# Two-layer transformer trunk with four attention branches and a feed-forward block

A Trainium2 kernel in Tile, and a series of changes to it. Each change is traced through the code, then its result is given.

`layer` registers weight jobs for each of two layers, and `run` walks them: each job's weights come in by DMA three jobs ahead, and `split` divides them into a rounded part on ScalarE and a remainder on VectorE. `mm3` then multiplies three pairs of parts on TensorE into PSUM. Other work (norms, rotary embedding, transposes, attention units, gates) is attached with `at` and `fat` to a quarter of a job and is emitted after that quarter's matmuls. Tiles come from tagged pools with fixed slot counts, such as 16 `t4` slots in SBUF and eight PSUM banks shared by `mm`, `s`, `tp` and `o`. Tile derives the semaphores from the order of accesses in the code, and `behind` adds extra ordering on one engine.

## The inputs

The reference program's inputs, by name, type and shape:

~~~text
x: float32 [1, 256, 1024]
norm1_g: float32 [2, 1024]
w_in: float32 [2, 1024, 12544]
qk_g: float32 [2, 4, 2, 64]
lam: float32 [2, 4, 64]
subln_g: float32 [2, 128]
rpb: float32 [2, 8, 15, 31]
w_branch: float32 [2, 4, 512, 1024]
w_out: float32 [2, 1024, 1024]
norm2_g: float32 [2, 1024]
w_up: float32 [2, 1024, 5632]
conv_w: float32 [2, 3, 5632]
conv_b: float32 [2, 5632]
w_down: float32 [2, 2816, 1024]
~~~

## The kernel

This version passes the check below. Parts that the changes do not touch are left out, as marked.

~~~python
import math
from contextlib import ExitStack
import numpy as np
import concourse.bass as bass
import concourse.tile as tile
from concourse import mybir
from concourse.masks import make_identity
F32 = mybir.dt.float32
F32R = mybir.dt.float32r
AF = mybir.ActivationFunctionType
ALU = mybir.AluOpType
AX = mybir.AxisListType
DM = 1024
S = 256
DEPTH = 2
HD = 64
DFF = 2816
N_IN = 12544
EPS = 1e-6
BIG = 1e30
AQ, AK, AV, BQ, BKV, CQ, CK, CV, DQ, DK, DV, GATES = (
    0, 512, 1024, 1536, 2048, 2304, 3840, 5376, 6912, 7424, 7936, 8448)
MA, MB, MC, MD = range(4)
LOAD_AHEAD = 3
def constants():
# ... lines 26 to 28 left out
    def angles(pos, dim):
        inv = np.float32(10000.0) ** (-(np.arange(0, dim, 2, dtype=np.float32) / np.float32(dim)))
        return (pos.astype(np.float32)[..., None] * inv.astype(np.float32)).astype(np.float32)
    def half_split(a):
        c, s = np.cos(a), np.sin(a)
        return np.concatenate([c, c], -1), np.concatenate([-s, s], -1)
# ... lines 35 to 55 left out
    return np.concatenate([rope.reshape(128, -1), maskd.reshape(128, -1), perm], 1), maskc
def half(a, t):
    return a[..., t * 128:(t + 1) * 128]
def four(p):
    return p.rearrange("p (k n) -> p k n", k=4)
ORDER = "qD kB kD qB kA vD qA vA gD0 kC1 kC0 qC1 bD0 gD1 vC0 qC0 qC2 bD1 kC2 vC1 vC2 gB0 bB0 gB1 bB1 gA0 bA0 gA1 bA1 gC0 bC0 gC1 bC1"
UNITS = {MD: (11, 0.85), MB: (9.75, 1.1), MA: (22.75, 1.1), MC: (37.5, 0.8)}
class Trunk:
    def __init__(self, tc, ctx, d):
        self.tc, self.nc, self.d = tc, tc.nc, d
        pool = lambda name, bufs, **kw: ctx.enter_context(tc.tile_pool(name=name, bufs=bufs, **kw))
        self.cp = pool("consts", 1)
        self.wp = pool("weights", 5)
        self.ap = pool("acts", 1)
        self.tp = pool("temps", 2)
        self.pp = pool("psum", 1, space=bass.MemoryType.PSUM)
        self.n = 0
        self.pairs = set()
        self.hold = {}
        self.late = set()
        self.jobs = []
        self.sched = {}
    def name(self, s):
        self.n += 1
        return f"{s}_{self.n}"
    def sb(self, pool, tag, shape, dt=F32, bufs=None):
        kw = {} if bufs is None else {"bufs": bufs}
        return pool.tile(shape, dt, tag=tag, name=self.name(tag), **kw)
    def t4(self, shape, dt=F32):
        return self.sb(self.ap, "t4", shape, dt, bufs=16)
    def ps(self, tag, shape=(128, 512)):
        bufs = {"mm": 4, "s": 1, "tp": 2, "o": 1}[tag]
        return self.pp.tile(list(shape), F32, tag=tag, name=self.name(tag), bufs=bufs)
    def small(self, tag, cols, bufs=4):
        return self.sb(self.tp, "sm_" + tag, [128, cols], F32, bufs=bufs)
    def setup(self):
        nc, d = self.nc, self.d
        self.x = self.cp.tile([128, 2, DM], F32, tag="x", name="x")
        self.ident = self.cp.tile([128, 128], F32, tag="ident", name="ident")
        make_identity(nc, self.ident)
        self.mhalf = self.cp.tile([128, 8], F32, tag="mhalf", name="mhalf")
        nc.gpsimd.memset(self.mhalf, -0.5)
        self.cst = self.cp.tile([128, 704], F32, tag="cst", name="cst")
        self.maskc = self.cp.tile([128, 2, 384], F32, tag="maskc", name="maskc")
        self.rope = self.cst[:, :512].rearrange("p (m c t d) -> p m c t d", m=2, c=2, t=2)
        self.maskd = self.cst[:, 512:576].rearrange("p (t k) -> p t k", t=2)
        self.perm = self.cst[:, 576:]
        self.hTh = self.cp.tile([128, 8, S], F32R, tag="hTh", name="hTh")
        self.hTl = self.cp.tile([128, 8, S], F32R, tag="hTl", name="hTl")
        self.tab = self.cp.tile([128, 3, 2, 2, 2, 64], F32, tag="tab", name="tab")
        self.dtab = self.cp.tile([128, 64], F32, tag="dtab", name="dtab")
        self.cwT = self.cp.tile([128, 4, 44], F32, tag="cwT", name="cwT")
    def late_setup(self):
        nc, d = self.nc, self.d
        nc.sync.dma_start(self.cst, d["cst"])
        nc.sync.dma_start(self.maskc, d["maskc"])
    def dram(self, name, offset, ap):
        t = self.d[name]
        return bass.AP(t.tensor, offset, ap)
    def rows(self, name, u, c0, n):
        return self.dram(name, u * DM + c0, [[4 * DM, 16], [64 * DM, 4], [1, n]])
    def load_g(self, l, which):
        g = self.t4([128, DM])
        self.nc.sync.dma_start(g, self.dram(which, l * DM, [[0, 128], [1, DM]]))
        return g
    def rsqrt_mean(self, dst, ss, n):
        nc = self.nc
        nc.gpsimd.tensor_scalar(dst, ss, EPS, None, op0=ALU.add)
        nc.gpsimd.tensor_tensor(dst, dst, self.mhalf[:, :n], ALU.pow)
    def prologue(self, l):
        nc = self.nc
        qkg = self.sb(self.tp, "qn", [128, 512], F32, bufs=3).rearrange("p (m k d) -> p m k d", m=4, k=2)
        nc.sync.dma_start(qkg, self.dram("qk_g", l * 512, [[0, 128], [1, 512]]))
        lam = self.sb(self.tp, "t2", [128, 512], F32, bufs=1)[:, :256].rearrange("p (a d) -> p a d", a=4)
        nc.sync.dma_start(lam, self.dram("lam", l * 256, [[0, 128], [1, 256]]))
        self.sg = self.sb(self.cp, "sg", [128, 1], F32, bufs=2)
# ... lines 132 to 159 left out
    def bias_loads(self, l):
        self.braw = []
        for t in range(2):
            raw = self.t4([128, 8, 125])
            for s in range(2):
                cb = 2 * t + s
                off = l * 3720 + 124 + min(max(16 * cb - 8, 0), 32) - 16 * cb
                for r in range(4):
                    self.nc.sync.dma_start(raw[64 * s + 16 * r:64 * s + 16 * r + 16],
                                           self.dram("rpb", off + 31 * r, [[1, 16], [465, 8], [1, 125]]))
            self.braw.append(raw)
    def neigh_bias(self, slots=None):
        self.G = self.sb(self.ap, "G", [128, 2048], F32, bufs=1)
        self.dbias = self.G.rearrange("p (t h k) -> p t h k", t=2, h=8)
        for i in range(4):
            t, h = i // 2, 4 * (i % 2)
            p = self.ps(("s", "tp", "tp", "o")[i])
            self.nc.tensor.matmul(p[:, :500], self.perm, self.braw[t][:, h:h + 4, :], start=True, stop=True)
            if slots is None:
                self.bias_out(p, t, h)
            else:
                self.at(slots + i, 2, lambda p=p, t=t, h=h: self.bias_out(p, t, h, (self.last_split,)))
    def bias_out(self, p, t, h, after=None):
        base, mb = p[:], self.maskd[:, t, :]
        mk = bass.AP(mb.tensor, mb.offset, [mb.ap[0], (0, 4), (4, 8), (1, 4)])
        for j in range(4):
            rows = bass.AP(base.tensor, base.offset + 125 * j, [base.ap[0], (31, 4), (4, 8), (1, 4)])
            out = self.dbias[:, t, h + j, :].rearrange("p (u c r) -> p r c u", u=4, c=8)
            with self.behind(after):
                self.nc.vector.tensor_tensor(out, mk, rows, ALU.subtract)
    def conv_params(self, l):
        nc = self.nc
        raw = self.t4([44, 4, 128])
        nc.sync.dma_start(raw[:, 0:3, :], self.dram("conv_w", l * 3 * 2 * DFF, [[128, 44], [2 * DFF, 3], [1, 128]]))
        nc.sync.dma_start(raw[:, 3, :], self.dram("conv_b", l * 2 * DFF, [[128, 44], [1, 128]]))
        self.cwraw = raw
    def conv_transpose(self):
        p = self.ps("tp")
        for j in range(4):
            self.nc.tensor.transpose(p[:, j * 44:(j + 1) * 44], self.cwraw[:, j, :], self.ident[:44, :44])
        self.nc.vector.tensor_copy(self.cwT, p[:, :176].rearrange("p (j c) -> p j c", j=4))
    def add_jobs(self, *jobs):
        self.jobs.extend(jobs)
    def load(self, j):
        if j >= len(self.jobs):
            return
        job = self.jobs[j]
        job["w"] = self.sb(self.wp, "w", [128, 2048], F32, bufs=3)
        for dst, src in job["src"](job["w"][:]):
            self.nc.sync.dma_start(dst, src)
    def split(self, i):
        j, c = divmod(i, 2)
        if j >= len(self.jobs):
            return
        job = self.jobs[j]
        hi = self.sb(self.wp, "hi", [128, 1024], F32R, bufs=5)
        lo = self.sb(self.wp, "lo", [128, 1024], F32R, bufs=5)
        w = job["w"][:, c * 1024:(c + 1) * 1024]
        self.nc.scalar.copy(hi, w)
        self.last_split = self.nc.vector.tensor_tensor(lo, w, hi[:].bitcast(F32), ALU.subtract).ins
        job.setdefault("hl", []).append((hi, lo))
    def at(self, j, q, fn):
        self.sched.setdefault((j, q), []).append(fn)
    def fat(self, s, fn):
        j = math.floor(s)
        self.at(j, int((s - j) * 4), fn)
    def run(self):
        for j in range(1, LOAD_AHEAD):
            self.load(j)
        for i in range(3):
            self.split(i)
        for j, job in enumerate(self.jobs):
            first, second = j in self.pairs, j - 1 in self.pairs
            self.load(j + LOAD_AHEAD)
            if not second:
                self.split(2 * j + 3)
            for fn in self.sched.get((j, -1), []):
                fn()
            for q in range(4):
                src, sq = job, q
                if first:
                    src, sq = self.jobs[j + q // 2], q % 2
                elif second:
                    src, sq = self.jobs[j - 1 + q // 2], 2 + q % 2
                src["mm"](src["hl"], sq)
                if q == 1 and j not in self.late:
                    with self.behind(self.hold.get((j, 0))):
                        self.split(2 * j + (3 if second else 4))
                for fn in self.sched.get((j, q), []):
                    fn()
            if second:
                with self.behind(self.hold.get((j, 1))):
                    if j in self.late:
                        self.split(2 * j + 3)
                    self.split(2 * j + 4)
    def behind(self, last):
        stack = ExitStack()
        for i in last or ():
            stack.enter_context(self.tc.issue_after(i))
        return stack
    def mm3(self, out, xh, xl, wh, wl, first, last, stationary_w=False):
        mm = self.nc.tensor.matmul
        if stationary_w:
            mm(out, wh, xh, start=first, stop=False)
            mm(out, wl, xh, start=False, stop=False)
            mm(out, wh, xl, start=False, stop=last)
        else:
            mm(out, xh, wh, start=first, stop=False)
            mm(out, xh, wl, start=False, stop=False)
            mm(out, xl, wh, start=False, stop=last)
    def tok_block(self, src, xs, kt0, nkt, tot, out, cols, tile_major=False, local=False):
        steps = [(k, t) for k in range(nkt) for t in range(2)]
        if tile_major:
            steps = [(k, t) for t in range(2) for k in range(nkt)]
        per = len(steps) // 4
        nh = nkt // 2
        def mm(hl, q):
            xh, xl = xs()
            o = out()
            hv, lv = ([hl[h][i].rearrange("p (k n) -> p k n", k=nh) for h in range(len(hl))] for i in range(2))
            todo = steps[q * per:(q + 1) * per]
            if tile_major and isinstance(o[1], tuple) and q >= 2:
                todo = [(k, 1) for k in range(nkt)]
            for k, t in todo:
                kt = kt0 + k
                kx = k if local else kt
                h, lo = hv[k // nh], lv[k // nh]
                parts = [(o[t], 0, cols)] if not isinstance(o[t], tuple) else [(o[t][i], i * cols // 2, cols // 2) for i in range(2)]
                if tile_major and len(parts) == 2:
                    parts = [parts[q - 2]]
                for p, c0, cn in parts:
                    self.mm3(p[:, :cn], half(xh[:, kx, :], t), half(xl[:, kx, :], t), h[:, k % nh, c0:c0 + cn], lo[:, k % nh, c0:c0 + cn], kt == 0, kt == tot - 1)
        return {"src": src, "mm": mm}
    def wsrc(self, name, base, ld, row0, nkt, col0, cols):
        def src(w):
            return [(w.rearrange("p (k n) -> p k n", k=nkt),
                     self.dram(name, base + row0 * ld + col0, [[ld, 128], [128 * ld, nkt], [1, cols]]))]
        return src
    def in_block(self, l, col0, tile_major=False):
        cell = {}
        def out():
            if "o" not in cell:
                cell["o"] = [self.ps("mm"), self.ps("mm")]
            return cell["o"]
        xs = lambda: (self.hTh, self.hTl)
        for h in range(2):
            self.add_jobs(self.tok_block(self.wsrc("w_in", l * DM * N_IN, N_IN, h * 512, 4, col0, 512),
                                         xs, h * 4, 4, 8, out, 512, tile_major=tile_major))
        return cell
    def norm_vec(self, t, g, ss, n):
        nc = self.nc
        rs = self.small("nr", 1)
        nc.vector.tensor_scalar(rs, ss[:, 0:1], ss[:, 1:2], EPS, op0=ALU.add, op1=ALU.add)
        if n == 3:
            nc.vector.tensor_tensor(rs, rs, ss[:, 2:3], ALU.add)
        nc.gpsimd.tensor_tensor(rs, rs, self.mhalf[:, :1], ALU.pow)
        xn = self.t4([128, DM])
        for i in range(2):
            s = slice(i * 512, (i + 1) * 512)
            nc.vector.scalar_tensor_tensor(xn[:, s], self.x[:, t, s], rs[:, 0:1], g[i] if isinstance(g, list) else g[:, s], op0=ALU.mult, op1=ALU.mult)
        return xn
    def norm_tr(self, t, xn, by_token=False):
        for i in range(2):
            p = self.ps("mm")
            for k in range(4):
                self.last_tr = self.nc.tensor.transpose(p[:, k * 128:(k + 1) * 128], xn[:, i * 512 + k * 128:i * 512 + (k + 1) * 128], self.ident).ins
            hl = [a[:, i * 4:i * 4 + 4, :] for a in (self.hTh, self.hTl)]
            if not by_token:
                last = self.evac_split([(four(p), *(half(a, t) for a in hl))])
                continue
            pv = p.rearrange("p (k u c r) -> p u k c r", k=4, u=2, c=16)
            tv = [a.rearrange("p k (r c u) -> p u k c r", r=4, c=16) for a in hl]
            last = self.evac_split([(pv[:, u], tv[0][:, 2 * t + u], tv[1][:, 2 * t + u]) for u in range(2)])
        return last
    def evac_split(self, parts, scale=None):
        nc = self.nc
        for p, h, lo in parts:
            i0 = nc.scalar.copy(h, p) if scale is None else nc.scalar.activation(h, p, AF.Copy, scale=scale)
        for p, h, lo in parts:
            if scale is None:
                i1 = nc.vector.tensor_tensor(lo, p, h.bitcast(F32), ALU.subtract)
            else:
                i1 = nc.vector.scalar_tensor_tensor(lo, p, scale, h.bitcast(F32), op0=ALU.mult, op1=ALU.subtract)
        return i0.ins, i1.ins
    def sumsq(self, t, cols, ss, i, vector=False):
        junk = self.sb(self.tp, "sq", [128, 512], F32, bufs=1)
        if vector:
            xs = self.x[:, t, cols]
            self.nc.vector.tensor_tensor_reduce(junk[:, :cols.stop - cols.start], xs, xs, 1.0 / DM, 0.0, ALU.mult, ALU.add, ss[:, i:i + 1])
            return
        self.nc.scalar.activation(junk[:, :cols.stop - cols.start], self.x[:, t, cols], AF.Square, scale=1.0 / 32.0,
                                  accum_out=ss[:, i:i + 1])
    def qk_vec(self, p, t, m, k, nh, res):
        nc = self.nc
        w = nh * 64
        sq = self.sb(self.tp, "sq", [128, 512], F32, bufs=1)
        nc.scalar.activation(sq[:, :w], p[:, :w], AF.Square, scale=0.125)
        rs = self.small("qr", 8)
        hv = lambda a: a.rearrange("p (h d) -> p h d", d=64)
        nc.vector.tensor_reduce(rs[:, :nh], hv(sq[:, :w]), AX.X, ALU.add)
        self.rsqrt_mean(rs[:, :nh], rs[:, :nh], nh)
        qn = self.sb(self.tp, "qn", [128, 512], F32, bufs=3)
        nc.vector.tensor_tensor(hv(qn[:, :w]), hv(p[:, :w]), rs[:, :nh].unsqueeze(2).to_broadcast([128, nh, 64]), ALU.mult)
        if m == MD:
            if k == 1:
                nc.vector.tensor_tensor(hv(qn[:, :w]), hv(qn[:, :w]),
                                        self.dtab.unsqueeze(1).to_broadcast([128, nh, 64]), ALU.mult)
        else:
            t2 = self.sb(self.tp, "t2", [128, 512], F32, bufs=1)
            hw = 16 if m == MB else 32
            rv = lambda a: a.rearrange("p (h b w) -> p h b w", b=2, w=hw)
            tv = lambda a: a.rearrange("p (a b w) -> p a b w", b=2, w=hw)
            na = 64 // (2 * hw)
            for a in range(na):
                for b in range(2):
                    o = t2[:, :w].rearrange("p (h a b w) -> p h a b w", a=na, b=2, w=hw)[:, :, a, b, :]
                    i = qn[:, :w].rearrange("p (h a b w) -> p h a b w", a=na, b=2, w=hw)[:, :, a, 1 - b, :]
                    sv = tv(self.tab[:, m, k, 1, t, :])[:, a, b, :]
                    nc.vector.tensor_tensor(o, i, sv.unsqueeze(1).to_broadcast([128, nh, hw]), ALU.mult)
            nc.vector.tensor_tensor(hv(qn[:, :w]), hv(qn[:, :w]),
                                    self.tab[:, m, k, 0, t, :].unsqueeze(1).to_broadcast([128, nh, 64]), ALU.mult)
            nc.vector.tensor_tensor(qn[:, :w], qn[:, :w], t2[:, :w], ALU.add)
        res[t] = qn
    def head_transpose(self, qn):
        p = self.ps("tp")
        for i in range(4):
            self.nc.tensor.transpose(p[:, i * 128:(i + 1) * 128], qn[:, i * 128:(i + 1) * 128], self.ident)
        return p
    def qk_transpose(self, res, t, dst, m, k):
        nc = self.nc
        qn = res[t]
        if m == MB and k == 1:
            p = self.ps("tp")
            dup = self.sb(self.tp, "t2", [128, 512], F32, bufs=1)
            src = qn[:, :128].rearrange("p (g d) -> p g d", g=2).unsqueeze(2).to_broadcast([128, 2, 2, 64])
            nc.vector.tensor_copy(dup[:, :256].rearrange("p (g r d) -> p g r d", g=2, r=2), src)
            for i in range(2):
                nc.tensor.transpose(p[:, i * 128:(i + 1) * 128], dup[:, i * 128:(i + 1) * 128], self.ident)
            self.evac_split([(p[:, :256].rearrange("p (k n) -> p k n", k=2), half(dst[:, 0], t), half(dst[:, 1], t))])
            return
        p = self.head_transpose(qn)
        if m == MD and k == 0:
            src = p.rearrange("p (k u c j) -> p u k c j", k=4, u=2, c=4)
            out = dst.rearrange("p k (c u j) -> p u k c j", c=4, u=4)
            for u in range(2):
                nc.scalar.copy(out[:, 2 * t + u], src[:, u])
            return
        nc.scalar.copy(dst[:, :, t * 128:(t + 1) * 128], p.rearrange("p (k n) -> p k n", k=4))
    def unit(self, u):
        return {"S": lambda: self.score(u), "T": lambda: self.transp(u), "V": lambda: self.pv(u)}
    def dense_score(self, out, st, h, t):
        mm = self.nc.tensor.matmul
        q = half(st["qs"][h % 2][:, h // 2], t)
        if "ks" not in st:
            for i in range(2):
                mm(out, q, st["kT"][0][:, i, h // 4, :], start=i == 0, stop=i == 1)
            return
        r = slice(64 * (h % 2), 64 * (h % 2) + 64)
        mm(out, q, st["ks"][h % 2][:, h // 2, :], start=True, stop=False)
        mm(out, q[r], st["ks"][2][r, h // 2, :], start=False, stop=True)
    def score(self, u):
        nc = self.nc
        m, t = u["m"], u["t"]
        st = u["st"]
        p = self.ps("s")
        e = self.sb(self.tp, "e", [128, 512], F32, bufs=3)
        u["e"] = e
        if "sums" not in st:
            st["sums"] = {}
        if t not in st["sums"]:
            st["sums"][t] = self.small("sums", 8)
        sums = st["sums"][t]
        if m == MC:
            h = u["h"]
            pr, r = h // 2, slice(64 * (h % 2), 64 * (h % 2) + 64)
            self.dense_score(p[:, :256], st, h, t)
            for b in range(2):
                bs = slice(t * 128 + 64 * b, t * 128 + 64 * b + 64)
                for g in (1, 2):
                    c0 = 256 + 64 * ((g - 1) if b == 0 else (2 - g))
                    nc.tensor.matmul(p[64 * b:64 * b + 64, c0:c0 + 64], st["qT"][g][r, pr, bs], st["kT"][g][r, pr, bs], start=True, stop=True)
            mn = self.small("mn", 4)
            nc.vector.tensor_tensor_reduce(e[:, :384], p[:, :384], self.maskc[:, t, :], 1.0, 3e38, ALU.add, ALU.min, mn[:, 0:1])
            nc.scalar.activation(e[:, :384], e[:, :384], AF.Exp, scale=-1.0, bias=mn[:, 0:1], accum_out=sums[:, h:h + 1])
            return
        if m == MD:
            mn = self.small("mn", 4)
            heads = [2 * i + u["k"] for i in range(4)]
            r = slice(64 * u["k"], 64 * u["k"] + 64)
            for i, h in enumerate(heads):
                kv = st["kT"][0][r, h // 2, :].rearrange("p (u x) -> p u x", u=4)
                for s in range(2):
                    cb = 2 * t + s
                    c0 = min(max(16 * cb - 8, 0), 32)
                    nc.tensor.matmul(p[64 * s:64 * s + 64, i * 128:(i + 1) * 128], st["qT"][0][r, h // 2, 64 * cb:64 * cb + 64],
                                     kv[:, :, c0:c0 + 32], start=True, stop=True)
            for i, h in enumerate(heads):
                s = slice(i * 128, (i + 1) * 128)
                nc.vector.tensor_tensor_reduce(e[:, s], p[:, s], self.dbias[:, t, h, :], 1.0, 3e38, ALU.add, ALU.min, mn[:, i:i + 1])
                nc.scalar.activation(e[:, s], e[:, s], AF.Exp, scale=-1.0, bias=mn[:, i:i + 1], accum_out=sums[:, h:h + 1])
# ... lines 460 to 568 left out
    def o_tiles(self, st):
        if "oT" not in st:
            st["oT"] = [self.t4([128, 4, S], F32R) for i in range(2)]
        return st["oT"]
    def o_over_q(self, st, o, pairs, t0, n):
        st["oT"] = st["qs"]
        oh, ol = (a[:, pairs, t0:t0 + n] for a in st["oT"])
        ov = o.rearrange("p (a i q) -> p a i q", a=2, q=n)
        self.evac_split([(ov[:64, a], oh[64 * a:64 * a + 64], ol[64 * a:64 * a + 64]) for a in range(2)])
    def o_transpose(self, st, m, t):
# ... lines 579 to 585 left out
        if m == MD:
            pv = p.rearrange("p (k s u j) -> p s k u j", k=4, s=2, u=4)
            v = lambda a: a.rearrange("p k (u t s j) -> p t s k u j", u=4, t=2, s=2)[:, t]
            self.evac_split([(pv[:, s], v(oh)[:, s], v(ol)[:, s]) for s in range(2)])
        else:
            self.evac_split([(four(p), half(oh, t), half(ol, t))], scale=st["scale"][:, 0:1] if m == MA else None)
    def layer(self, l):
        nc = self.nc
        base = len(self.jobs)
        J = lambda s: base + s
        if not hasattr(self, "neglam_l"):
            self.neglam_l, self.sg_l = {}, {}
        def start():
            if l == 0:
                self.late_setup()
                self.bias_loads(0)
            self.prologue(l)
            if l == 0:
                self.neigh_bias()
            self.neglam_l[l] = self.neglam
            self.sg_l[l] = self.sg
        stt = [{"qT": {}, "kT": {}, "v": []} for _ in range(4)]
        slot = [0]
        def qk(m, k, c, col0, tile_major=False):
# ... lines 610 to 613 left out
            def vec(t):
                self.qk_vec(cell["o"][t], t, m, k, 8, res)
            def tr(t):
                T = stt[m]["kT" if k else "qT"]
                if t == 0:
                    T[c] = self.t4([128, 4, S])
                self.qk_transpose(res, t, T[c], m, k)
            def tr_q(t):
                if t == 0:
                    stt[m]["qs"] = [self.t4([128, 4, S], F32R) for i in range(2)]
                p = self.head_transpose(res[t])
                self.evac_split([(four(p[64 * i:64 * i + 64]), half(a[64 * i:64 * i + 64], t), half(a[64 - 64 * i:128 - 64 * i], t))
                                 for i, a in enumerate(stt[m]["qs"])])
            def tr_k(t):
                if t == 0:
                    stt[m]["ks"] = [self.t4([128, 4, S], F32R) for i in range(3)]
                p = self.head_transpose(res[t])
                lo = stt[m]["ks"][2]
                for i in range(2):
                    r = slice(64 * i, 64 * i + 64)
                    hi = stt[m]["ks"][i]
                    for j in range(2):
                        nc.scalar.copy(half(hi[64 * j:64 * j + 64], t), four(p[r]))
                    nc.vector.tensor_tensor(half(lo[r], t), four(p[r]), half(hi[r], t).bitcast(F32), ALU.subtract)
            f = tr if m == MD or c else (tr_k if k else tr_q)
            self.at(J(e), 3, lambda: vec(0))
            self.at(J(e), 3, lambda: vec(1))
            self.at(J(e + 2), 0, lambda: f(0))
            self.at(J(e + 2), 2, lambda: f(1))
        def vblock(m, col0, g=0):
            cell = self.in_block(l, col0)
            slot[0] += 2
            e = slot[0] - 1
            def ev():
                v = stt[m]["v"]
                if g == 0:
                    v.append(self.t4([128, 2, 512]))
                elif g == 1:
                    v.extend([self.t4([128, 2, 512]), self.t4([128, 2, 512])])
                for t in range(2):
                    o = cell["o"][t]
# ... lines 655 to 657 left out
                    for b in range(2):
                        r = slice(64 * b, 64 * b + 64)
                        w = r if g == 1 else slice(64 - 64 * b, 128 - 64 * b)
                        nc.scalar.copy(v[1 + b][w, t, :], o[r])
            def windows():
                v = stt[MD]["v"]
                for i in range(2):
                    v.append(self.t4([128, 2, 512]))
                for cb in range(4):
                    c0 = min(max(16 * cb - 8, 0), 32)
                    for u in range(4):
                        nc.sync.dma_start(v[1 + cb // 2][32 * u:32 * u + 32, cb % 2, :],
                                          v[0][64 * (u % 2) + c0:64 * (u % 2) + c0 + 32, u // 2, :])
            self.at(J(e), 3, ev)
            if m == MD:
                self.at(J(e + 1), 1, windows)
        def bkv():
            cell = {}
            def out():
                if "o" not in cell:
                    cell["o"] = [self.ps("mm"), self.ps("mm")]
                return cell["o"]
            self.add_jobs(self.tok_block(self.wsrc("w_in", l * DM * N_IN, N_IN, 0, 8, BKV, 256),
                                         lambda: (self.hTh, self.hTl), 0, 8, 8, out, 256))
            slot[0] += 1
            e = slot[0] - 1
            res = {}
            def vec():
                v = stt[MB]["v"] = self.t4([128, 2, 2, 128], F32R)
                for t in range(2):
                    self.qk_vec(cell["o"][t], t, MB, 1, 2, res)
                    self.evac_split([(cell["o"][t][:, 128:256], v[:, 0, t], v[:, 1, t])])
            def tr(t):
                T = stt[MB]["kT"]
                if t == 0:
                    T[0] = self.t4([128, 2, 2, S], F32R)
                self.qk_transpose(res, t, T[0], MB, 1)
# ... lines 695 to 697 left out
        def gate(i, c):
            cell = self.in_block(l, GATES + i * DM + c * 512)
            slot[0] += 2
            e = slot[0] - 1
            def ev():
                self.gates = self.sb(self.ap, "gates", [128, 2, 512], F32, bufs=1)
                for t in range(2):
                    nc.scalar.activation(self.gates[:, t], cell["o"][t], AF.Tanh, scale=0.5)
            self.at(J(e), 3, ev)
        def branch(i, c, first):
            cell = {}
            def out():
                if "o" not in cell:
                    cell["o"] = [self.ps("mm"), self.ps("mm")]
                return cell["o"]
# ... lines 713 to 717 left out
            def ev():
                if first and c == 0:
                    self.G = self.sb(self.ap, "G", [128, 2048], F32, bufs=1)
                for t in range(2):
                    g, mg = self.gates[:, t], self.mslice(c, t)
                    if first:
                        nc.vector.scalar_tensor_tensor(mg, g, 1.0, cell["o"][t], op0=ALU.add, op1=ALU.mult)
                    else:
                        nc.vector.scalar_tensor_tensor(g, g, 1.0, cell["o"][t], op0=ALU.add, op1=ALU.mult)
                        nc.vector.tensor_tensor(mg, mg, g, ALU.add)
            self.at(J(e), 3, ev)
        def units(m, s0, step=1):
            n = {MA: 4, MB: 4, MC: 8, MD: 2}[m]
            i = 0
            for t in range(2):
                for k in range(n):
                    u = {"m": m, "t": t, "st": stt[m], "l": l, "last": k == n - 1, ("h" if m == MC else "k"): k}
                    s = s0 + i * step
                    self.fat(J(s), lambda u=u: self.score(u))
                    self.fat(J(s + 1.25), lambda u=u: self.transp(u))
                    self.fat(J(s + 2), lambda u=u: self.pv(u))
                    i += 1
        def scale_a():
            stt[MA]["scale"] = self.sg_l[l]
# ... lines 742 to 771 left out
        def merged_t(i, t):
            if i not in mt:
                mt[i] = (self.t4([128, 4, S], F32R), self.t4([128, 4, S], F32R))
            p = self.ps("tp")
            for k in range(4):
                nc.tensor.transpose(p[:, k * 128:(k + 1) * 128], self.mslice(i, t)[:, k * 128:(k + 1) * 128], self.ident)
            self.evac_split([(four(p), half(mt[i][0][:], t), half(mt[i][1][:], t))], scale=0.5)
# ... lines 779 to 782 left out
        def wout_out(c):
            def out():
                if c not in acc:
                    acc[c] = [self.ps("mm"), self.ps("mm")]
                    if c == 1:
                        acc[c][1] = (acc[c][1], self.ps("o"))
                return acc[c]
            return out
# ... lines 791 to 795 left out
        sst = {}
        def resid(t, cols, src, i):
            if t not in sst:
                sst[t] = self.small("ss", 4)
            xs = self.x[:, t, cols]
            nc.vector.tensor_tensor(xs, xs, src, ALU.add)
            self.sumsq(t, cols, sst[t], i, vector=(t, i) == (1, 2))
        def out_c0(t):
            resid(t, slice(0, 512), acc[0][t], 0)
        def pre_norm2():
            self.g2 = self.load_g(l, "norm2_g")
            self.conv_params(l)
# ... lines 808 to 835 left out
        def up(p, z, cells):
            def mm(hl, q):
                for c in range(2):
                    if "o" not in cells[c]:
                        cells[c]["o"] = self.ps("mm")
                hv, lv = (a.rearrange("p (k n) -> p k n", k=4) for a in hl[q // 2])
                for k in (2 * q, 2 * q + 1):
                    for c in range(2):
                        cs = slice(c * 128, (c + 1) * 128)
                        self.mm3(cells[c]["o"][:, z * 256:(z + 1) * 256], self.hTh[:, k, :], self.hTl[:, k, :], hv[:, k % 4, cs], lv[:, k % 4, cs],
                                 k == 0, k == 7, stationary_w=True)
# ... lines 847 to 875 left out
        def down(i):
            def mm(hl, q):
                if not dacc:
                    dacc.extend([self.ps("s"), self.ps("tp"), self.ps("tp"), self.ps("o")])
                steps = [(k, t) for k in range(2) for t in range(2)]
                pairs = [(steps[q][0], steps[q][1], c) for c in range(2)]
                if i == 9:
                    pairs = [(q % 2, q // 2, c) for c in range(2)]
                if i == 10:
                    pairs = [(k, q // 2, q % 2) for k in range(2)]
                for k, t, c in pairs:
                    kt = 2 * i + k
                    g, gl = gh[kt // 4]
                    sl = slice(t * 128, (t + 1) * 128)
                    cs = slice(c * 512, (c + 1) * 512)
                    self.mm3(dacc[2 * t + c][:, :], g[:, kt % 4, sl], gl[:, kt % 4, sl], hl[k][0][:, cs], hl[k][1][:, cs], kt == 0, kt == 21)
            self.add_jobs({"src": self.wsrc("w_down", l * DFF * DM, DM, i * 256, 2, 0, 1024), "mm": mm})
            slot[0] += 1
        for i in range(11):
# ... lines 895 to 897 left out
        def fin(t, c):
            cs = slice(c * 512, (c + 1) * 512)
            xs = self.x[:, t, cs]
            nc.vector.tensor_tensor(xs, xs, dacc[2 * t + c], ALU.add)
            if l + 1 == DEPTH:
                for u in (2 * t, 2 * t + 1):
                    (nc.sync, nc.scalar)[u % 2].dma_start(self.rows("out", u, c * 512, 512), self.x[64 * (u % 2):64 * (u % 2) + 64, t, cs])
                return
            if c == 0:
                sst2[t] = self.small("ss", 4)
            self.sumsq(t, cs, sst2[t], c)
            if c == 1:
                xn = self.norm_vec(t, self.g1, sst2[t], 2)
                if t == 0:
                    self.hold[J(e), 0] = self.norm_tr(0, xn)
                else:
                    self.at(J(e + 1), 0, lambda: self.norm_tr(1, xn))
        if l + 1 < DEPTH:
            def lg():
                self.g1 = self.load_g(l + 1, "norm1_g")
            self.at(J(e - 12), -1, lg)
        self.pairs.add(J(e - 1))
        for t in range(2):
            for c in range(2):
                self.at(J(e - 1 + t), 2 + c, lambda t=t, c=c: fin(t, c))
    def mslice(self, c, t):
        o = c * 1024 + t * 512
        return self.G[:, o:o + 512]
    def keep_warm(self, n, w):
        p = self.ps("s")
        for i in range(n):
            last = self.nc.tensor.matmul(p[:, :w], self.ident, self.cst[:, :w], start=True, stop=True).ins
        return (last,)
    def first_norm(self):
        nc, d = self.nc, self.d
        warm = self.small("warm", 1, 1)
        nc.scalar.activation(warm, self.mhalf[:, :1], AF.Exp)
        job = self.jobs[0]
        job["w"] = self.sb(self.wp, "w", [128, 2048], F32, bufs=3)
        (dst, src), = job["src"](job["w"][:])
        for t in range(2):
            for u in (2 * t, 2 * t + 1):
                nc.sync.dma_start(self.x[64 * (u % 2):64 * (u % 2) + 64, t, :], self.rows("x", u, 0, DM))
            nc.sync.dma_start(dst[:, 2 * t:2 * t + 2], bass.AP(src.tensor, src.offset + t * 256 * N_IN, [src.ap[0], (src.ap[1][0], 2), src.ap[2]]))
            if t == 0:
                row = self.t4([1, DM])
                nc.scalar.dma_start(row, self.dram("norm1_g", 0, [[DM, 1], [1, DM]]))
        ones = self.small("ones", 128, 1)[:1]
        nc.gpsimd.memset(ones, 1.0)
        g = [self.ps("mm") for i in range(2)]
        for i in range(2):
            nc.tensor.matmul(g[i], ones, row[:, i * 512:(i + 1) * 512], start=True, stop=True)
        for t in range(2):
            ss = self.small("ss", 4)
            for i in range(2):
                self.sumsq(t, slice(i * 512, (i + 1) * 512), ss, i)
            xn = self.norm_vec(t, g, ss, 2)
            if t == 0:
                self.norm_tr(0, xn)
            else:
                self.at(0, 0, lambda: self.norm_tr(1, xn))
def trunk_kernel(tc, d):
    with ExitStack() as ctx:
        k = Trunk(tc, ctx, d)
        for l in range(DEPTH):
            k.layer(l)
        k.setup()
        k.first_norm()
        k.run()
_INS = ["x", "norm1_g", "w_in", "qk_g", "lam", "subln_g", "rpb", "w_branch", "w_out", "norm2_g", "w_up", "conv_w", "conv_b", "w_down"]
def build(shapes):
    import concourse.bacc as _bacc
    nc = _bacc.Bacc("TRN2", target_bir_lowering=False, num_devices=1)
    d = {n: nc.dram_tensor(f"in_{n}_dram", s, mybir.dt.float32, kind="ExternalInput").ap() for n, s in shapes.items()}
    d["out"] = nc.dram_tensor("out_0_dram", (1, S, DM), mybir.dt.float32, kind="ExternalOutput").ap()
    with tile.TileContext(nc, schedule_with_timeline_sim=True) as tc:
        trunk_kernel(tc, d)
    return nc
def kernel(**inputs):
    from concourse.bass_utils import run_bass_kernel_spmd as _run
    arrays = {n: np.ascontiguousarray(inputs[n]) for n in _INS}
    arrays["cst"], arrays["maskc"] = constants()
    nc = build({n: a.shape for n, a in arrays.items()})
    r = _run(nc, [{f"in_{n}_dram": a for n, a in arrays.items()}], core_ids=[0])
    return r.results[0]["out_0_dram"]
~~~

## The check

Each version is built for the chip and then run in the instruction-level simulator with its race detector on. The run must end, and the outputs must be finite and agree with the reference within bounds. A version can fail by a data race (a PSUM bank conflict among them), a semaphore race, a deadlock, NaN or inf, wrong values, a read of memory that it has not written, or a refusal by the build. The simulator fills memory that was never written with NaN and refuses most reads of bytes that still belong to an earlier tile. Tile gives a tile its slot at its first write; tiles of one tag take their slots in the order in which the code first writes them, while other ready work may be reordered; a deadlock over slots is found when the kernel is built.

## Change 1, to the kernel above

~~~diff
--- before.py
+++ after.py
@@ -414,9 +414,8 @@
             for i in range(2):
                 mm(out, q, st["kT"][0][:, i, h // 4, :], start=i == 0, stop=i == 1)
             return
-        r = slice(64 * (h % 2), 64 * (h % 2) + 64)
-        mm(out, q, st["ks"][h % 2][:, h // 2, :], start=True, stop=False)
-        mm(out, q[r], st["ks"][2][r, h // 2, :], start=False, stop=True)
+        for i in range(2):
+            mm(out, q, st["ks"][2 * i + h % 2][:, h // 2, :], start=i == 0, stop=i == 1)
     def score(self, u):
         nc = self.nc
         m, t = u["m"], u["t"]
@@ -626,15 +625,15 @@
                                  for i, a in enumerate(stt[m]["qs"])])
             def tr_k(t):
                 if t == 0:
-                    stt[m]["ks"] = [self.t4([128, 4, S], F32R) for i in range(3)]
+                    stt[m]["ks"] = [self.t4([128, 4, S], F32R) for i in range(4)]
                 p = self.head_transpose(res[t])
-                lo = stt[m]["ks"][2]
                 for i in range(2):
                     r = slice(64 * i, 64 * i + 64)
-                    hi = stt[m]["ks"][i]
+                    hi, lo = stt[m]["ks"][i], stt[m]["ks"][2 + i]
                     for j in range(2):
                         nc.scalar.copy(half(hi[64 * j:64 * j + 64], t), four(p[r]))
-                    nc.vector.tensor_tensor(half(lo[r], t), four(p[r]), half(hi[r], t).bitcast(F32), ALU.subtract)
+                    for j in range(2):
+                        nc.vector.tensor_tensor(half(lo[64 * j:64 * j + 64], t), four(p[r]), half(hi[r], t).bitcast(F32), ALU.subtract)
             f = tr if m == MD or c else (tr_k if k else tr_q)
             self.at(J(e), 3, lambda: vec(0))
             self.at(J(e), 3, lambda: vec(1))
~~~

The second product in `dense_score` now uses all 128 partitions, and `tr_k` makes four `ks` tiles instead of three, each low-part tile holding one head parity's remainder in both partition halves. Two things are to be checked: whether `ks[2 * i + h % 2]` pairs each head's high and low keys with the matching halves of `qs`, and whether the sixteen `t4` slots cover every tile live at once.

`tr_q` leaves head parity i's rounded query in half i of `qs[i]` and its remainder in the other half. `tr_k` fills both halves of `ks[i]` with the rounded key and both halves of `ks[2 + i]` with its remainder, so the pairing in `dense_score` holds.

Block qC1 ends at job 22, so its `tr(0)` runs in job 24. `t4` then holds two output tiles each for D and B, A's four `ks`, two `qs` and one `v`, C's `kT[1]` and four `ks`: 2 + 2 + 7 + 5 = 16. qC1's `T[1]`, first written by the last `nc.scalar.copy` of `qk_transpose`, is the seventeenth.

That copy empties the `tp` tiles of `tr(0)` and `tr(1)`, so both `tp` slots stay full. A's remaining transposes queue behind them, and A's seven tiles stay. C's `score` reads `T[1]`, so C's five stay. bD1 and bB0 come behind vC0, whose `ev` needs a later `t4` slot and keeps two of four `mm`, and behind qC0 and qC2, whose four `qn` (three slots) need `tp`. No slot returns.

Verdict: it deadlocks.

Result: the version deadlocked.

~~~text
DeadlockException: Deadlock detected!
Tile t4_403_2007 (needed by I-2013, InstTensorCopy from kernel.py::407) is waiting for a slot of tag 't4' of pool 'acts' (bufs=16); all of that tag's slots are held by t4_135_725, t4_136_726, t4_164_856, t4_165_857, t4_166_858, t4_167_859, t4_251_1286, t4_252_1287, t4_266_1361, t4_288_1468, t4_289_1469, t4_343_1741, t4_366_1850, t4_367_1851, t4_368_1852, t4_369_1853.
Tile tp_414_2064 (needed by I-2065, InstMatmult from kernel.py::495) is waiting for a slot of tag 'tp' of pool 'psum' (bufs=2); all of that tag's slots are held by tp_404_2008, tp_407_2030.
Tile e_455_2247 (needed by I-2254, InstActivation from kernel.py::470) is waiting for a slot of tag 'e' of pool 'temps' (bufs=3); all of that tag's slots are held by e_395_1979, e_426_2116, e_435_2165.
[cut]
~~~

## Change 2, to the kernel above

~~~diff
--- before.py
+++ after.py
@@ -82,7 +82,7 @@
         kw = {} if bufs is None else {"bufs": bufs}
         return pool.tile(shape, dt, tag=tag, name=self.name(tag), **kw)
     def t4(self, shape, dt=F32):
-        return self.sb(self.ap, "t4", shape, dt, bufs=16)
+        return self.sb(self.ap, "t4", shape, dt, bufs=18)
     def ps(self, tag, shape=(128, 512)):
         bufs = {"mm": 4, "s": 1, "tp": 2, "o": 1}[tag]
         return self.pp.tile(list(shape), F32, tag=tag, name=self.name(tag), bufs=bufs)
@@ -414,9 +414,8 @@
             for i in range(2):
                 mm(out, q, st["kT"][0][:, i, h // 4, :], start=i == 0, stop=i == 1)
             return
-        r = slice(64 * (h % 2), 64 * (h % 2) + 64)
-        mm(out, q, st["ks"][h % 2][:, h // 2, :], start=True, stop=False)
-        mm(out, q[r], st["ks"][2][r, h // 2, :], start=False, stop=True)
+        for i in range(2):
+            mm(out, q, st["ks"][2 * i + h % 2][:, h // 2, :], start=i == 0, stop=i == 1)
     def score(self, u):
         nc = self.nc
         m, t = u["m"], u["t"]
@@ -626,15 +625,15 @@
                                  for i, a in enumerate(stt[m]["qs"])])
             def tr_k(t):
                 if t == 0:
-                    stt[m]["ks"] = [self.t4([128, 4, S], F32R) for i in range(3)]
+                    stt[m]["ks"] = [self.t4([128, 4, S], F32R) for i in range(4)]
                 p = self.head_transpose(res[t])
-                lo = stt[m]["ks"][2]
                 for i in range(2):
                     r = slice(64 * i, 64 * i + 64)
-                    hi = stt[m]["ks"][i]
+                    hi, lo = stt[m]["ks"][i], stt[m]["ks"][2 + i]
                     for j in range(2):
                         nc.scalar.copy(half(hi[64 * j:64 * j + 64], t), four(p[r]))
-                    nc.vector.tensor_tensor(half(lo[r], t), four(p[r]), half(hi[r], t).bitcast(F32), ALU.subtract)
+                    for j in range(2):
+                        nc.vector.tensor_tensor(half(lo[64 * j:64 * j + 64], t), four(p[r]), half(hi[r], t).bitcast(F32), ALU.subtract)
             f = tr if m == MD or c else (tr_k if k else tr_q)
             self.at(J(e), 3, lambda: vec(0))
             self.at(J(e), 3, lambda: vec(1))
@@ -967,7 +966,7 @@
 _INS = ["x", "norm1_g", "w_in", "qk_g", "lam", "subln_g", "rpb", "w_branch", "w_out", "norm2_g", "w_up", "conv_w", "conv_b", "w_down"]
 def build(shapes):
     import concourse.bacc as _bacc
-    nc = _bacc.Bacc("TRN2", target_bir_lowering=False, num_devices=1)
+    nc = _bacc.Bacc("TRN2", target_bir_lowering=False, num_devices=1, dynamic_dma_scratch_size=2048)
     d = {n: nc.dram_tensor(f"in_{n}_dram", s, mybir.dt.float32, kind="ExternalInput").ap() for n, s in shapes.items()}
     d["out"] = nc.dram_tensor("out_0_dram", (1, S, DM), mybir.dt.float32, kind="ExternalOutput").ap()
     with tile.TileContext(nc, schedule_with_timeline_sim=True) as tc:
~~~

The change gives `dense_score` full-height low-part keys from a fourth `ks` tile, raises `t4` to 18 slots and sets `dynamic_dma_scratch_size=2048`. Two things are to be checked: whether the enlarged `t4` tag fits in SBUF beside the other pools and the smaller scratch, and whether both halves of `ks[2]` and `ks[3]` hold the remainder of the head that `dense_score` reads there.

A `t4` slot holds 1024 four-byte elements, 4 KiB a partition, so two more cost 8 KiB. The Trainium skill's SBUF page counts 16 KiB a partition for the DMA descriptor scratch; taken as bytes a partition, 2048 gives 14 KiB back, so 6 KiB more is free than in the version it starts from. The scratch serves descriptors made by GpSimd, and the printed DMAs are issued from `nc.sync` and `nc.scalar`. Demand for slots rises by one `ks` tile for A and one for C, which the two new slots cover: at qC1's `T[1]`, four output tiles of B and D, A's seven, C's five and `T[1]` make 17 of 18.

In `tr_k`, `p[r]` with `r` at 64·i holds the heads of parity i. Both copies of `hi` and both subtractions into `lo` take `p[r]`, and the subtractions read `hi[r]`, so `ks[2 + i]` has the same remainder in both halves. With i = 1, `dense_score` reads `ks[2 * i + h % 2]`, the remainder for parity `h % 2`, against that head's rounded query and query remainder.

Verdict: it passes the check.

Result: the version passed the check.

## Change 3, to the kernel above

This one passes the check and is taken as given; a later change starts from it.

~~~diff
--- before.py
+++ after.py
@@ -252,6 +252,21 @@
                     if j in self.late:
                         self.split(2 * j + 3)
                     self.split(2 * j + 4)
+        with self.behind((self.last_mm,)):
+            self.layouts()
+    def layouts(self):
+        z = self.sb(self.wp, "hi", [128, 1024], F32R, bufs=5)
+        self.nc.gpsimd.memset(z[:].bitcast(F32), 0.0)
+        b = self.sb(self.tp, "e", [128, 1024], mybir.dt.bfloat16, bufs=3)
+        self.nc.gpsimd.memset(b, 0.0)
+        p = self.ps("mm")
+        v = z[:]
+        at = lambda off, *dims: bass.AP(v.tensor, v.offset + off, [v.ap[0], *dims])
+        kinds = [(z[:, :128], at(0, (1, 512))), (z[:, :128], at(8, (1, 512))), (z[:, :128], at(8, (0, 256), (1, 2))),
+                 (z[:, :128], at(8, (16, 32), (1, 16))), (z[:, :128], at(0, (2, 512))), (b[:, :128], b[:, :512])]
+        for w, m in kinds:
+            for i in range(3):
+                self.nc.tensor.matmul(p, w, m, start=i == 0, stop=i == 2)
     def behind(self, last):
         stack = ExitStack()
         for i in last or ():
@@ -266,7 +281,7 @@
         else:
             mm(out, xh, wh, start=first, stop=False)
             mm(out, xh, wl, start=False, stop=False)
-            mm(out, xl, wh, start=False, stop=last)
+            self.last_mm = mm(out, xl, wh, start=False, stop=last).ins
     def tok_block(self, src, xs, kt0, nkt, tot, out, cols, tile_major=False, local=False):
         steps = [(k, t) for k in range(nkt) for t in range(2)]
         if tile_major:
~~~

## Change 4, on top of change 3

~~~diff
--- before.py
+++ after.py
@@ -82,7 +82,7 @@
         kw = {} if bufs is None else {"bufs": bufs}
         return pool.tile(shape, dt, tag=tag, name=self.name(tag), **kw)
     def t4(self, shape, dt=F32):
-        return self.sb(self.ap, "t4", shape, dt, bufs=16)
+        return self.sb(self.ap, "t4", shape, dt, bufs=18)
     def ps(self, tag, shape=(128, 512)):
         bufs = {"mm": 4, "s": 1, "tp": 2, "o": 1}[tag]
         return self.pp.tile(list(shape), F32, tag=tag, name=self.name(tag), bufs=bufs)
@@ -226,7 +226,7 @@
     def run(self):
         for j in range(1, LOAD_AHEAD):
             self.load(j)
-        for i in range(3):
+        for i in range(1, 3):
             self.split(i)
         for j, job in enumerate(self.jobs):
             first, second = j in self.pairs, j - 1 in self.pairs
@@ -333,8 +333,8 @@
             s = slice(i * 512, (i + 1) * 512)
             nc.vector.scalar_tensor_tensor(xn[:, s], self.x[:, t, s], rs[:, 0:1], g[i] if isinstance(g, list) else g[:, s], op0=ALU.mult, op1=ALU.mult)
         return xn
-    def norm_tr(self, t, xn, by_token=False):
-        for i in range(2):
+    def norm_tr(self, t, xn, by_token=False, halves=(0, 1)):
+        for i in halves:
             p = self.ps("mm")
             for k in range(4):
                 self.last_tr = self.nc.tensor.transpose(p[:, k * 128:(k + 1) * 128], xn[:, i * 512 + k * 128:i * 512 + (k + 1) * 128], self.ident).ins
@@ -357,7 +357,7 @@
                 i1 = nc.vector.scalar_tensor_tensor(lo, p, scale, h.bitcast(F32), op0=ALU.mult, op1=ALU.subtract)
         return i0.ins, i1.ins
     def sumsq(self, t, cols, ss, i, vector=False):
-        junk = self.sb(self.tp, "sq", [128, 512], F32, bufs=1)
+        junk = self.sb(self.tp, "t2" if vector else "sq", [128, 512], F32, bufs=1)
         if vector:
             xs = self.x[:, t, cols]
             self.nc.vector.tensor_tensor_reduce(junk[:, :cols.stop - cols.start], xs, xs, 1.0 / DM, 0.0, ALU.mult, ALU.add, ss[:, i:i + 1])
@@ -429,9 +429,8 @@
             for i in range(2):
                 mm(out, q, st["kT"][0][:, i, h // 4, :], start=i == 0, stop=i == 1)
             return
-        r = slice(64 * (h % 2), 64 * (h % 2) + 64)
-        mm(out, q, st["ks"][h % 2][:, h // 2, :], start=True, stop=False)
-        mm(out, q[r], st["ks"][2][r, h // 2, :], start=False, stop=True)
+        for i in range(2):
+            mm(out, q, st["ks"][2 * i + h % 2][:, h // 2, :], start=i == 0, stop=i == 1)
     def score(self, u):
         nc = self.nc
         m, t = u["m"], u["t"]
@@ -641,15 +640,15 @@
                                  for i, a in enumerate(stt[m]["qs"])])
             def tr_k(t):
                 if t == 0:
-                    stt[m]["ks"] = [self.t4([128, 4, S], F32R) for i in range(3)]
+                    stt[m]["ks"] = [self.t4([128, 4, S], F32R) for i in range(4)]
                 p = self.head_transpose(res[t])
-                lo = stt[m]["ks"][2]
                 for i in range(2):
                     r = slice(64 * i, 64 * i + 64)
-                    hi = stt[m]["ks"][i]
+                    hi, lo = stt[m]["ks"][i], stt[m]["ks"][2 + i]
                     for j in range(2):
                         nc.scalar.copy(half(hi[64 * j:64 * j + 64], t), four(p[r]))
-                    nc.vector.tensor_tensor(half(lo[r], t), four(p[r]), half(hi[r], t).bitcast(F32), ALU.subtract)
+                    for j in range(2):
+                        nc.vector.tensor_tensor(half(lo[64 * j:64 * j + 64], t), four(p[r]), half(hi[r], t).bitcast(F32), ALU.subtract)
             f = tr if m == MD or c else (tr_k if k else tr_q)
             self.at(J(e), 3, lambda: vec(0))
             self.at(J(e), 3, lambda: vec(1))
@@ -945,6 +944,8 @@
         return (last,)
     def first_norm(self):
         nc, d = self.nc, self.d
+        zero = self.sb(self.wp, "hi", [128, 1024], F32R, bufs=5)
+        nc.vector.memset(zero[:].bitcast(F32), 0.0)
         warm = self.small("warm", 1, 1)
         nc.scalar.activation(warm, self.mhalf[:, :1], AF.Exp)
         job = self.jobs[0]
@@ -965,12 +966,18 @@
         for t in range(2):
             ss = self.small("ss", 4)
             for i in range(2):
-                self.sumsq(t, slice(i * 512, (i + 1) * 512), ss, i)
+                self.sumsq(t, slice(i * 512, (i + 1) * 512), ss, i, vector=i == 1)
             xn = self.norm_vec(t, g, ss, 2)
             if t == 0:
-                self.norm_tr(0, xn)
+                last = self.norm_tr(0, xn, halves=(0,))
+                with self.behind(last):
+                    self.split(0)
+                self.norm_tr(0, xn, halves=(1,))
             else:
-                self.at(0, 0, lambda: self.norm_tr(1, xn))
+                def second():
+                    with self.behind((self.last_mm,)):
+                        self.norm_tr(1, xn)
+                self.at(0, 1, second)
 def trunk_kernel(tc, d):
     with ExitStack() as ctx:
         k = Trunk(tc, ctx, d)
@@ -982,7 +989,7 @@
 _INS = ["x", "norm1_g", "w_in", "qk_g", "lam", "subln_g", "rpb", "w_branch", "w_out", "norm2_g", "w_up", "conv_w", "conv_b", "w_down"]
 def build(shapes):
     import concourse.bacc as _bacc
-    nc = _bacc.Bacc("TRN2", target_bir_lowering=False, num_devices=1)
+    nc = _bacc.Bacc("TRN2", target_bir_lowering=False, num_devices=1, dynamic_dma_scratch_size=2048)
     d = {n: nc.dram_tensor(f"in_{n}_dram", s, mybir.dt.float32, kind="ExternalInput").ap() for n, s in shapes.items()}
     d["out"] = nc.dram_tensor("out_0_dram", (1, S, DM), mybir.dt.float32, kind="ExternalOutput").ap()
     with tile.TileContext(nc, schedule_with_timeline_sim=True) as tc:
~~~

The change adds the fourth `ks` tile with 18 `t4` slots and a smaller DMA scratch, moves `split(0)` into `first_norm`, puts vector `sumsq` scratch in `t2`, and delays the second `norm_tr`. Two things are to be checked: whether no matmul of job 0 reads the second token half of `hTh` or `hTl` before `second` writes it, and whether job 0's `hl` holds its two halves in order.

`run` emits the matmuls of q = 1, then `split(4)`, then what is registered at (0, 1), then q = 2. With `tile_major`, `tok_block` gives q = 0 and q = 1 the four steps with t = 0 and begins t = 1 at q = 2. The version it starts from writes the second token half after q = 0, which fits only that order, since the other one reads t = 1 at q = 0. So `second` precedes every read of its half. Its transposes follow `last_mm`, the last matmul of q = 1, which needs nothing from `second`.

`first_norm` calls `split(0)` after the DMAs into `job["w"]`, and `run` goes on with `split(1)`, so job 0's `hl` is columns 0 to 1023, then 1024 to 2047. `zero` and splits 0 to 3 fill the five `hi` slots; `zero` has no reader, so its slot serves `split(4)`.

The two added `ks` tiles, one for A and one for C, meet two added `t4` slots, 8 KiB against 14 KiB released by the scratch.

Verdict: it passes the check.

Result: the version passed the check.

## Change 5, on top of change 4

~~~diff
--- before.py
+++ after.py
@@ -82,7 +82,7 @@
         kw = {} if bufs is None else {"bufs": bufs}
         return pool.tile(shape, dt, tag=tag, name=self.name(tag), **kw)
     def t4(self, shape, dt=F32):
-        return self.sb(self.ap, "t4", shape, dt, bufs=18)
+        return self.sb(self.ap, "t4", shape, dt, bufs=16)
     def ps(self, tag, shape=(128, 512)):
         bufs = {"mm": 4, "s": 1, "tp": 2, "o": 1}[tag]
         return self.pp.tile(list(shape), F32, tag=tag, name=self.name(tag), bufs=bufs)
@@ -951,13 +951,20 @@
         job = self.jobs[0]
         job["w"] = self.sb(self.wp, "w", [128, 2048], F32, bufs=3)
         (dst, src), = job["src"](job["w"][:])
-        for t in range(2):
-            for u in (2 * t, 2 * t + 1):
-                nc.sync.dma_start(self.x[64 * (u % 2):64 * (u % 2) + 64, t, :], self.rows("x", u, 0, DM))
-            nc.sync.dma_start(dst[:, 2 * t:2 * t + 2], bass.AP(src.tensor, src.offset + t * 256 * N_IN, [src.ap[0], (src.ap[1][0], 2), src.ap[2]]))
-            if t == 0:
-                row = self.t4([1, DM])
-                nc.scalar.dma_start(row, self.dram("norm1_g", 0, [[DM, 1], [1, DM]]))
+        part = lambda k, n: (dst[:, k:k + n], bass.AP(src.tensor, src.offset + k * 128 * N_IN, [src.ap[0], (src.ap[1][0], n), src.ap[2]]))
+        xrows = lambda u: (self.x[64 * (u % 2):64 * (u % 2) + 64, u // 2, :], self.rows("x", u, 0, DM))
+        row = self.t4([1, DM])
+        nc.sync.dma_start(*xrows(0))
+        nc.scalar.dma_start(*xrows(1))
+        nc.sync.dma_start(*part(0, 1))
+        nc.scalar.dma_start(row, self.dram("norm1_g", 0, [[DM, 1], [1, DM]]))
+        nc.scalar.dma_start(*part(1, 1))
+        nc.sync.dma_start(*part(2, 2))
+        for u in (2, 3):
+            nc.sync.dma_start(*xrows(u))
+        p = self.ps("s")
+        for i in range(16):
+            nc.tensor.matmul(p, zero[:, :128], zero[:, :512], start=True, stop=True)
         ones = self.small("ones", 128, 1)[:1]
         nc.gpsimd.memset(ones, 1.0)
         g = [self.ps("mm") for i in range(2)]
~~~

The change sets `t4` back to 16 slots, divides the opening loads into pieces over the sync and scalar queues, and adds sixteen matmuls on `zero`. Two things are to be checked: whether the `xrows` and `part` transfers fill all of `self.x` and job 0's `w`, and whether 16 `t4` slots suffice for the tiles live together, the four `ks` tiles included.

`xrows(u)` addresses 64 partitions from `64 * (u % 2)` in token tile `u // 2`, and u = 0, 1, 2, 3 all occur, so `self.x` is full. `part(0, 1)`, `part(1, 1)` and `part(2, 2)` cover the four row blocks of job 0's `w`, from source rows 0, 128 and 256. The loads hold.

`tr_k` makes four `ks` tiles each for A and C. With A's two `qs` and one `v`, C's `kT[1]` and two output tiles each for B and D, 16 of 16 `t4` slots are taken when qC1's `tr(0)`, in job 24, has to copy into `T[1]`.

The copy waits, so the `head_transpose` tiles of `tr(0)` and `tr(1)` keep both `tp` slots. A's later transposes stand behind them, and A frees none of its seven. C's five wait for scores that read `T[1]`. For D, bD1 needs two of four `mm`: vC0, whose `ev` needs a later `t4` slot, keeps two, and qC0 and qC2, whose four `qn` share three slots and need `tp`, cannot both give theirs back. B's branch comes later still. The circle is closed.

Verdict: it deadlocks.

Result: the version deadlocked.

~~~text
DeadlockException: Deadlock detected!
Tile t4_405_2027 (needed by I-2033, InstTensorCopy from kernel.py::422) is waiting for a slot of tag 't4' of pool 'acts' (bufs=16); all of that tag's slots are held by t4_137_745, t4_138_746, t4_166_876, t4_167_877, t4_168_878, t4_169_879, t4_253_1306, t4_254_1307, t4_268_1381, t4_290_1488, t4_291_1489, t4_345_1761, t4_368_1870, t4_369_1871, t4_370_1872, t4_371_1873.
Tile tp_416_2084 (needed by I-2085, InstMatmult from kernel.py::510) is waiting for a slot of tag 'tp' of pool 'psum' (bufs=2); all of that tag's slots are held by tp_406_2028, tp_409_2050.
Tile e_457_2267 (needed by I-2274, InstActivation from kernel.py::485) is waiting for a slot of tag 'e' of pool 'temps' (bufs=3); all of that tag's slots are held by e_397_1999, e_428_2136, e_437_2185.
[cut]
~~~

## Change 6, on top of change 4

~~~diff
--- before.py
+++ after.py
@@ -226,7 +226,7 @@
     def run(self):
         for j in range(1, LOAD_AHEAD):
             self.load(j)
-        for i in range(1, 3):
+        for i in range(3):
             self.split(i)
         for j, job in enumerate(self.jobs):
             first, second = j in self.pairs, j - 1 in self.pairs
@@ -951,13 +951,20 @@
         job = self.jobs[0]
         job["w"] = self.sb(self.wp, "w", [128, 2048], F32, bufs=3)
         (dst, src), = job["src"](job["w"][:])
-        for t in range(2):
-            for u in (2 * t, 2 * t + 1):
-                nc.sync.dma_start(self.x[64 * (u % 2):64 * (u % 2) + 64, t, :], self.rows("x", u, 0, DM))
-            nc.sync.dma_start(dst[:, 2 * t:2 * t + 2], bass.AP(src.tensor, src.offset + t * 256 * N_IN, [src.ap[0], (src.ap[1][0], 2), src.ap[2]]))
-            if t == 0:
-                row = self.t4([1, DM])
-                nc.scalar.dma_start(row, self.dram("norm1_g", 0, [[DM, 1], [1, DM]]))
+        part = lambda k, n: (dst[:, k:k + n], bass.AP(src.tensor, src.offset + k * 128 * N_IN, [src.ap[0], (src.ap[1][0], n), src.ap[2]]))
+        xrows = lambda u: (self.x[64 * (u % 2):64 * (u % 2) + 64, u // 2, :], self.rows("x", u, 0, DM))
+        row = self.t4([1, DM])
+        nc.sync.dma_start(*xrows(0))
+        nc.scalar.dma_start(*xrows(1))
+        nc.sync.dma_start(*part(0, 1))
+        nc.scalar.dma_start(row, self.dram("norm1_g", 0, [[DM, 1], [1, DM]]))
+        nc.scalar.dma_start(*part(1, 1))
+        nc.sync.dma_start(*part(2, 2))
+        for u in (2, 3):
+            nc.sync.dma_start(*xrows(u))
+        p = self.ps("s")
+        for i in range(16):
+            nc.tensor.matmul(p, zero[:, :128], zero[:, :512], start=True, stop=True)
         ones = self.small("ones", 128, 1)[:1]
         nc.gpsimd.memset(ones, 1.0)
         g = [self.ps("mm") for i in range(2)]
~~~

The loop at the head of `run` again starts at `split(0)`, the opening loads are divided over the sync and scalar queues, and sixteen matmuls on `zero` are added. Two things are to be checked: whether `hl[0]` and `hl[1]` of job 0 hold the first and second halves of its weights, and whether the `part` and `xrows` transfers fill job 0's `w` and `self.x` completely.

`first_norm` calls `self.split(0)` between the two halves of `norm_tr`, and the loop at the head of `run` now calls `split(0)`, `split(1)` and `split(2)`. `split` ends with `job.setdefault("hl", []).append((hi, lo))` and does not look at what is there. Job 0's list therefore has three entries: c = 0, c = 0, c = 1. With `nkt` = 4, `nh` is 2, and `hv[k // nh]` takes `hl[0]` for k = 0, 1 and `hl[1]` for k = 2, 3. `hl[1]` is columns 0 to 1023 of `w` again, weight rows 0 to 255, where rows 256 to 511 belong. `hl[2]`, which has them, is never read by a matmul.

The loads hold: `part` covers row blocks 0, 1 and 2 to 3, and `xrows` covers both halves of both token tiles.

Both copies were written, so nothing is NaN, and the unread third pair returns its slots. Job 0 is the first half of qD, so 256 of its 1024 input features meet the wrong weights. D's queries in layer 0 are wrong, and the error reaches the output.

Verdict: it gives wrong values.

Result: the version gave wrong values.

~~~text
output 0 (1, 256, 1024): relative error 5.072e-01 (under 2e-2 is asked for); farthest at (0, 72, 689): 14.068368911743164 for -8.69904899597168
~~~

## Change 7, on top of change 2

~~~diff
--- before.py
+++ after.py
@@ -226,7 +226,7 @@
     def run(self):
         for j in range(1, LOAD_AHEAD):
             self.load(j)
-        for i in range(3):
+        for i in range(1, 3):
             self.split(i)
         for j, job in enumerate(self.jobs):
             first, second = j in self.pairs, j - 1 in self.pairs
@@ -318,8 +318,8 @@
             s = slice(i * 512, (i + 1) * 512)
             nc.vector.scalar_tensor_tensor(xn[:, s], self.x[:, t, s], rs[:, 0:1], g[i] if isinstance(g, list) else g[:, s], op0=ALU.mult, op1=ALU.mult)
         return xn
-    def norm_tr(self, t, xn, by_token=False):
-        for i in range(2):
+    def norm_tr(self, t, xn, by_token=False, halves=(0, 1)):
+        for i in halves:
             p = self.ps("mm")
             for k in range(4):
                 self.last_tr = self.nc.tensor.transpose(p[:, k * 128:(k + 1) * 128], xn[:, i * 512 + k * 128:i * 512 + (k + 1) * 128], self.ident).ins
@@ -342,7 +342,7 @@
                 i1 = nc.vector.scalar_tensor_tensor(lo, p, scale, h.bitcast(F32), op0=ALU.mult, op1=ALU.subtract)
         return i0.ins, i1.ins
     def sumsq(self, t, cols, ss, i, vector=False):
-        junk = self.sb(self.tp, "sq", [128, 512], F32, bufs=1)
+        junk = self.sb(self.tp, "t2" if vector else "sq", [128, 512], F32, bufs=1)
         if vector:
             xs = self.x[:, t, cols]
             self.nc.vector.tensor_tensor_reduce(junk[:, :cols.stop - cols.start], xs, xs, 1.0 / DM, 0.0, ALU.mult, ALU.add, ss[:, i:i + 1])
@@ -929,6 +929,8 @@
         return (last,)
     def first_norm(self):
         nc, d = self.nc, self.d
+        zero = self.sb(self.wp, "hi", [128, 1024], F32R, bufs=5)
+        nc.vector.memset(zero[:].bitcast(F32), 0.0)
         warm = self.small("warm", 1, 1)
         nc.scalar.activation(warm, self.mhalf[:, :1], AF.Exp)
         job = self.jobs[0]
@@ -949,10 +951,13 @@
         for t in range(2):
             ss = self.small("ss", 4)
             for i in range(2):
-                self.sumsq(t, slice(i * 512, (i + 1) * 512), ss, i)
+                self.sumsq(t, slice(i * 512, (i + 1) * 512), ss, i, vector=i == 1)
             xn = self.norm_vec(t, g, ss, 2)
             if t == 0:
-                self.norm_tr(0, xn)
+                last = self.norm_tr(0, xn, halves=(0,))
+                with self.behind(last):
+                    self.split(0)
+                self.norm_tr(0, xn, halves=(1,))
             else:
                 self.at(0, 0, lambda: self.norm_tr(1, xn))
 def trunk_kernel(tc, d):
~~~

The change moves `split(0)` from `run` into `first_norm` between the two halves of `norm_tr(0, xn)`, adds a zeroed `hi` tile, and computes one `sumsq` per token tile on VectorE with `t2` scratch. Two things are to be checked: whether each weight half is split once and in order into `hl`, and whether the `hi` and `t2` slots come free for later tiles in their first-write order.

`split(0)` stands in `first_norm` after the DMAs that fill `job["w"]`, and `run` starts at `split(1)`. Each call appends once, so job 0's `hl` is c = 0, then c = 1; `split(2)` and `split(3)` give job 1 its pair. `behind(last)` places the copy and the subtraction after the evacuation of `norm_tr`'s first half, which needs nothing from `split(0)`. The calls with `halves=(0,)` and `halves=(1,)` still write all eight row blocks of the first token tile.

`zero` is the first `hi` tile and splits 0 to 3 take the other four of five slots. `split(4)`, at q = 1 of job 0, needs a sixth; `zero` has a memset and no reader, so its slot is free by itself. In `t2` each vector `sumsq` tile has one write and no reader, since its sum goes to `ss`, so the one slot passes to the next tile in code order. The scale `1.0 / DM` equals the square of ScalarE's `1.0 / 32.0`, so both columns of `ss` have one unit.

Verdict: it passes the check.

Result: the version passed the check.
